# Five-stage transformer block: mixing, memory attention, neighbourhood attention and feed-forward layers

A Trainium2 kernel in Tile, and a series of changes to it. Each change is traced through the code, then its result is given.

The kernel runs `mix`, `memory`, `ffn1`, `neighbourhood` and `ffn2` over one 512-token sequence held feature-major in 128-partition tiles. Each projection splits both operands into an F32R high and low part, and TensorE accumulates three products per 128-row block in a PSUM bank. ScalarE and VectorE then evacuate, normalise and split the results, and GpSimd takes some of the elementwise work in SBUF. All SBUF and PSUM tiles come from tagged pools with fixed slot counts: such a tile takes its slot at its first write and gives it back after its last access, and the scheduler places the semaphores. In `neighbourhood`, the generator `fill` supplies projection and output work, and `pace` advances it between the attention steps of sixteen heads for as long as the amounts paid to `pace` exceed the costs that `fill` has yielded.

## The inputs

The reference program's inputs, by name, type and shape:

~~~text
x: float32 [1, 512, 1024]
mem: float32 [1, 256, 1024]
norm_mix: float32 [1, 1024]
w_in: float32 [1, 1024, 5120]
conv_w: float32 [1, 3, 512]
w_branch_a: float32 [1, 512, 1024]
w_branch_b: float32 [1, 512, 1024]
w_mix_out: float32 [1, 1024, 1024]
norm_mem_q: float32 [1, 1024]
norm_mem_kv: float32 [1, 1024]
w_mem_q: float32 [1, 1024, 1024]
w_mem_kv: float32 [1, 1024, 2048]
w_mem_o: float32 [1, 1024, 1024]
norm_ffn: float32 [1, 1024]
w_ffn_in: float32 [1, 1024, 5632]
w_ffn_out: float32 [1, 2816, 1024]
norm_final: float32 [1024]
c_2: float32 [1, 1024]
ctx_2: float32 [1, 256, 1024]
c_ctx_2: float32 [1024]
l0_w_mod_2: float32 [1024, 6144]
l0_b_mod_2: float32 [6144]
l0_norm1_2: float32 [1024]
l0_norm2_2: float32 [1024]
l0_na_w_qkv_2: float32 [1024, 3072]
l0_na_q_gain_2: float32 [64]
l0_na_k_gain_2: float32 [64]
l0_na_rpb_2: float32 [16, 15, 31]
l0_na_w_o_2: float32 [1024, 1024]
l0_ffn_w_up_2: float32 [1024, 5632]
l0_ffn_conv_w_2: float32 [3, 2816]
l0_ffn_conv_b_2: float32 [2816]
l0_ffn_w_down_2: float32 [2816, 1024]
l1_w_mod_2: float32 [1024, 6144]
l1_b_mod_2: float32 [6144]
l1_norm1_2: float32 [1024]
l1_norm2_2: float32 [1024]
l1_hy_w_in_2: float32 [1024, 3072]
l1_hy_b_in_2: float32 [3072]
l1_hy_short_w_2: float32 [3, 3072]
l1_hy_short_b_2: float32 [3072]
l1_hy_f_w1_2: float32 [33, 64]
l1_hy_f_b1_2: float32 [64]
l1_hy_f_w2_2: float32 [64, 64]
l1_hy_f_b2_2: float32 [64]
l1_hy_f_w3_2: float32 [64, 64]
l1_hy_f_b3_2: float32 [64]
l1_hy_f_wout_2: float32 [64, 2048]
l1_hy_f_freq_2: float32 [64]
l1_hy_d_bias_2: float32 [1024]
l1_hy_w_out_2: float32 [1024, 1024]
l1_hy_b_out_2: float32 [1024]
l1_ffn_w_up_2: float32 [1024, 5632]
l1_ffn_conv_w_2: float32 [3, 2816]
l1_ffn_conv_b_2: float32 [2816]
l1_ffn_w_down_2: float32 [2816, 1024]
~~~

## The kernel

This version passes the check below. Parts that the changes do not touch are left out, as marked.

~~~python
import contextlib
import numpy as np
import concourse.bacc as bacc
import concourse.bass as bass
import concourse.tile as tile
from concourse import mybir
from concourse.bass_utils import run_bass_kernel_spmd
F32 = mybir.dt.float32
F32R = mybir.dt.float32r
AF = mybir.ActivationFunctionType
ALU = mybir.AluOpType
AX = mybir.AxisListType
PSUM = bass.MemoryType.PSUM
D = 1024
KT = 8
T = 512
HID = 2816
NH = HID // 128
EPS = 1e-6
NEG = -1e30
VECS = [
    ("norm_mix", 8), ("norm_mem_q", 8), ("norm_mem_kv", 8), ("norm_ffn", 8), ("norm_final", 8),
    ("conv0", 4), ("conv1", 4), ("conv2", 4),
    ("norm1", 8), ("norm2", 8), ("c", 8), ("c_ctx", 8), ("b_mod", 48),
    ("qg", 1), ("kg", 1),
    ("cw0", 22), ("cw1", 22), ("cw2", 22), ("cb", 22),
]
VOFF = {}
_n = 0
for _name, _w in VECS:
    VOFF[_name] = (_n, _w)
    _n += _w
NVEC = _n
BANKS = {"lin": 3, "att": 4, "o": 1}
TAGS = {"x": 8, "mv": 16, "qk": 14, "v": 16, "A": 8, "P": 8, "pt": 6, "t": 9}
PACE = 2.29
PACE0 = 1.0
AHEAD = 3
LATE = 4
LAG = 2
STEP = 2
SB0 = 2.0
SB = 0.52
ADA_J = 2.6
ADA_M = 3.4
FILL = [("p", 1), ("p", 2), ("v", 1), ("p", 3), ("p", 4), ("v", 2), ("p", 5), ("p", 6), ("v", 3), ("p", 7)]
HIDDEN = ["qk"] * 7 + ["v"] * 4
def shape_constants():
    p = np.arange(128)
    ident = np.eye(128, dtype=np.float32)
    mean = np.full((128, 128), 1.0 / D, np.float32)
    block = np.where(p[:, None] // 64 == p[None, :] // 64, 1.0 / 64, 0.0).astype(np.float32)
    tri = np.where(p[:, None] >= p[None, :], -1.0, 0.0).astype(np.float32)
    neg = np.full((128, 128), -1.0, np.float32)
    emean = np.full((128, 128), EPS / D, np.float32)
    return np.concatenate([ident, mean, block, emean, tri, neg], axis=1)
def bias_index():
    pos = (np.arange(64) - 8) % 64
    queries = [np.arange(0, 16), np.arange(16, 32), np.arange(48, 64)]
    keys = [pos[0:32], pos[16:48], np.r_[pos[0:16], pos[48:64]]]
    blocks = []
    for qc, kc in zip(queries, keys):
        qc, kc = np.repeat(qc, 8)[:, None], np.repeat(kc, 8)[None, :]
        r = np.arange(8)
        qr, kr = np.tile(r, 16)[:, None], np.tile(r, 32)[None, :]
        start = np.clip(qc - 8, 0, 48)
        inside = (kc >= start) & (kc < start + 16)
        blocks.append(np.where(inside, (kr - qr + 7) * 31 + (kc - qc + 15), 15 * 31))
    return np.concatenate(blocks, axis=1)
def stationary(w):
    k, m = w.shape
    return w.reshape(k // 128, 128, m // 128, 128).transpose(2, 0, 1, 3)
def chunks(tiles):
    t = tiles.reshape(-1, 8, 128, 128)
    return np.ascontiguousarray(t.transpose(0, 2, 1, 3).reshape(-1, 128, 1024))
def moving(w, width, kper):
    k, m = w.shape
    t = w.reshape(k // (128 * kper), kper, 128, m // width, width).transpose(3, 0, 2, 1, 4)
    return np.ascontiguousarray(t.reshape(-1, 128, kper * width))
def feature_major(a):
    return np.ascontiguousarray(a.T.reshape(KT, 128, -1))
def layout(inp):
# ... lines 83 to 85 left out
    s_in = stationary(w_in)
    out["w_qk"] = chunks(np.stack([s_in[0:4], s_in[4:8]], axis=1))
    out["w_v"] = moving(w_in[:, 1024:1536], 512, 2)
    out["w_conv"] = chunks(np.stack([s_in[12:16], s_in[20:24], s_in[16:20]], axis=1))
# ... lines 90 to 97 left out
    def ffn_in(w):
        s = stationary(w)
        return chunks(np.stack([s[:NH], s[NH:]], axis=1))
    def ffn_out(w):
        s = stationary(w)
        return chunks(np.stack([s[:, :11], s[:, 11:]], axis=0))
# ... lines 104 to 131 left out
class Body:
    def __init__(self, tc, i, o, pools):
        self.tc, self.nc, self.i, self.o = tc, tc.nc, i, o
        self.cp, self.mp, self.wp, self.sp, self.pp, self.dp = pools
        self.turn = 0
        self.lin_tags = ["lin", "att"]
    def t(self, tag, dt=F32, cols=512):
        return self.mp.tile([128, cols], dt, tag=tag, bufs=TAGS[tag], padded_shape=[128, 512], name=tag)
    def small(self, cols):
        return self.sp.tile([128, cols], F32, tag="sm", bufs=24, padded_shape=[128, 8], name="sm")
    def bank(self, tag):
        return self.pp.tile([128, 512], F32, tag=tag, bufs=BANKS[tag], name=tag)
    def lin(self):
        self.turn += 1
        return self.bank(self.lin_tags[self.turn % len(self.lin_tags)])
    def att(self):
        return self.bank("att")
    def vec(self, name, j=0):
        a, w = VOFF[name]
        return self.V[:, a + j:a + j + 1]
    def mm(self, out, lhs, rhs, start, stop):
        return self.nc.tensor.matmul(out, lhs, rhs, start=start, stop=stop, skip_group_check=True)
    def chunk(self, src):
        nc = self.nc
        raw = self.wp.tile([128, 1024], F32, tag="raw", bufs=2, name="raw")
        nc.sync.dma_start(raw, src)
        wh = self.wp.tile([128, 1024], F32R, tag="wh", bufs=3, name="wh")
        nc.scalar.copy(wh, raw)
        wl = self.wp.tile([128, 1024], F32R, tag="wl", bufs=3, name="wl")
        nc.vector.tensor_sub(wl, raw, wh.bitcast(F32))
        return wh, wl
    def spread(self, src, tag):
        nc = self.nc
        raw = self.wp.tile([128, 1024], F32, tag="raw", bufs=2, name="raw")
        nc.sync.dma_start(raw, src)
        res = []
        for e in range(2):
            hi, lo = self.split(raw[:, e * 512:e * 512 + 512], tag)
            res += [(hi[:, s:s + 128], lo[:, s:s + 128]) for s in range(0, 512, 128)]
        return res
    def stream(self, name, ahead=False):
        src = self.i[name]
        state = {"c": -1, "w": None, "n": 0}
        if ahead:
            state["c"], state["w"] = 0, self.chunk(src[0])
        def nxt():
            c, off = divmod(state["n"], 8)
            if c != state["c"]:
                state["c"], state["w"] = c, self.chunk(src[c])
            state["n"] += 1
            s = slice(off * 128, off * 128 + 128)
            return state["w"][0][:, s], state["w"][1][:, s]
        return nxt
    def three(self, out, w, m, start, stop):
        (wh, wl), (mh, ml) = w, m
        self.mm(out, wh, mh, start, False)
        self.mm(out, wh, ml, False, False)
        self.mm(out, wl, mh, False, stop)
    def linear(self, nxt, mv, n=512):
        P = self.lin()
        for k in range(len(mv)):
            self.three(P[:, :n], nxt(), mv[k], k == 0, k == len(mv) - 1)
        return P
    def split(self, src, tag, n=512):
        nc = self.nc
        hi = self.t(tag, F32R, n)
        nc.scalar.copy(hi, src)
        lo = self.t(tag, F32R, n)
        nc.vector.tensor_sub(lo, src, hi.bitcast(F32))
        return hi, lo
    def split_scaled(self, src, col, tag, n=512):
        nc = self.nc
        hi = self.t(tag, F32R, n)
        nc.scalar.activation(hi, src, AF.Copy, scale=col)
        lo = self.t(tag, F32R, n)
        nc.vector.scalar_tensor_tensor(out=lo, in0=src, scalar=col, in1=hi.bitcast(F32),
                                       op0=ALU.mult, op1=ALU.subtract)
        return hi, lo
    def m2rstd(self, v, out, tmp, eps=EPS):
        nc = self.nc
        nc.scalar.activation(out, v, AF.Ln, bias=self.eps if eps == EPS else self.eps2)
        nc.scalar.activation(out, out, AF.Exp, scale=-0.5)
        last = nc.scalar.activation(tmp, out, AF.Square)
        nc.vector.scalar_tensor_tensor(out=tmp, in0=v, scalar=eps, in1=tmp, op0=ALU.add, op1=ALU.mult)
        nc.vector.scalar_tensor_tensor(out=out, in0=tmp, scalar=-3.0, in1=out, op0=ALU.add, op1=ALU.mult)
        return last
    def sumsq(self, tiles, n=512, cols=None):
        nc = self.nc
        acc = None
        for k, x in enumerate(tiles):
            q = self.t("t", F32, n)
            if cols is None:
                nc.scalar.activation(q, x, AF.Square)
            else:
                nc.scalar.activation(q, x, AF.Square, scale=cols(k))
            if acc is None:
                acc = q
            else:
                nc.vector.tensor_add(acc, acc, q)
        return acc
    def mean(self, acc, n=512):
        V = self.att()
        self.mm(V[:, :n], self.c_mean, acc, True, True)
        return V[:, :n]
    def rstd(self, v, n=512, tag="t", eps=EPS, last=False):
        nc = self.nc
        r = self.t(tag, F32, n)
        tmp = self.t("t", F32, n)
        norm = self.m2rstd(v, r, tmp, eps)
        nc.vector.tensor_scalar(r, r, -0.5, None, op0=ALU.mult)
        return (r, norm) if last else r
    def after(self, later, earlier):
        self.tc.add_manual_dep(later.ins, earlier.ins.name,
                               mybir.DependencyInfo(mybir.DependencyClass.NoSync, mybir.DependencyReason.DATA),
                               reason="table order")
    def tables(self):
        self.tc.keep_in_program_order(self.nc.scalar.preload_act_table_set("natural_log_exp_and_others"))
    def setup(self):
        nc, i = self.nc, self.i
        eps = self.cp.tile([128, 1], F32, name="eps")
        nc.vector.memset(eps, EPS)
        self.eps = eps
        start = self.cp.tile([128, 1], F32, name="start")
        nc.scalar.copy(start, eps)
        self.tables()
        self.V = self.cp.tile([128, NVEC], F32, name="V")
        nc.sync.dma_start(self.V, i["vec"])
        self.X = []
        for k in range(KT):
# ... lines 261 to 263 left out
            if k == 0:
                self.w_qk = self.stream("w_qk", True)
        eps2 = self.cp.tile([128, 1], F32, name="eps2")
        nc.vector.memset(eps2, EPS * EPS)
        self.eps2 = eps2
        ones = self.cp.tile([128, 1], F32, name="ones")
        nc.vector.memset(ones, 1.0)
        self.ones = ones
        g = self.cp.tile([128, 2], F32, name="g")
# ... lines 273 to 275 left out
        self.mods = self.cp.tile([128, 64], F32, name="mods")
    def constants(self):
        nc, i = self.nc, self.i
        C = self.cp.tile([128, 512], F32, name="C")
        nc.sync.dma_start(C, i["const"][:, 0:512])
        S = self.t("t", F32, 256)
        nc.sync.dma_start(S, i["const"][:, 512:768])
        self.ident, self.c_mean, self.c_block, self.c_emean = (C[:, j:j + 128] for j in range(0, 512, 128))
        R = self.cp.tile([128, 256], F32R, name="R")
        nc.scalar.copy(R, S)
        self.tri, self.neg = R[:, 0:128], R[:, 128:256]
    def adaln(self):
        nc = self.nc
        late = None
        for v in range(6):
            srcs = [(0, 0)] + ([(1, 48)] if v < 2 else [])
            for half in range(2):
                accs = [self.t("pt") for _ in srcs]
                for k in range(KT):
                    if k == LATE and late:
                        self.adaln_columns(*late)
                    w = self.t("t")
                    nc.sync.dma_start(w, self.i["w_mod"][v, k, :, half * 512:half * 512 + 512])
                    for (src, _), acc in zip(srcs, accs):
# ... lines 300 to 302 left out
                        else:
                            nc.vector.scalar_tensor_tensor(out=acc, in0=w, scalar=col, in1=acc,
                                                           op0=ALU.mult, op1=ALU.add)
                    yield 0.66 * len(srcs)
                late = v, half, srcs, accs
        self.adaln_columns(*late)
    def adaln_columns(self, v, half, srcs, accs):
        nc = self.nc
        b = VOFF["b_mod"][0] + v * 8 + half * 4
        for (src, off), acc in zip(srcs, accs):
            P = self.att()
            for j in range(4):
                nc.tensor.transpose(P[:, j * 128:j * 128 + 128], acc[:, j * 128:j * 128 + 128], self.ident)
            o = off + v * 8 + half * 4
            m = self.mods[:, o:o + 4]
            nc.vector.tensor_reduce(m, P.rearrange("p (j k) -> p j k", j=4), axis=AX.X, op=ALU.add)
            nc.vector.tensor_add(m, m, self.V[:, b:b + 4])
    def mod(self, v, k, ctx=False):
        o = (48 if ctx else 0) + v * 8 + k
        return self.mods[:, o:o + 1]
    def sb_scores(self, K, Q1, Q2, st):
        nc = self.nc
        st["z"], st["sp"] = [], []
        for parts in ([0], [1], [2, 3]):
# ... lines 327 to 346 left out
            for d, w in off:
                st["z"].append(z[:, d:d + w])
                st["sp"].append((hi[:, d:d + w], lo[:, d:d + w]))
            yield
    def causal(self, a):
        self.nc.gpsimd.affine_select(out=a, in_=a, pattern=[[1, 128]], compare_op=ALU.is_gt, fill=0.0, base=0,
                                     channel_multiplier=-1)
    def sb_values(self, h, st, oacc):
        nc = self.nc
        z, sp = st["z"], st["sp"]
        O = self.bank("o")
        parts = []
        def apply(kb):
            v = self.SV[kb][h // 4][:, (h % 4) * 128:(h % 4) * 128 + 128]
            for n, a in enumerate(parts[kb]):
                self.mm(O[:, kb * 128:512], v, a, kb == 0 and n == 0, n == 1)
        for kb in (3, 2, 1, 0):
            for kk in range(kb, 4):
# ... lines 365 to 368 left out
        for kb in (0, 1, 2, 3):
# ... lines 370 to 377 left out
            parts.append((hi, lo))
            yield
            if kb >= LAG:
                apply(kb - LAG)
        for kb in range(4 - LAG, 4):
            apply(kb)
            yield
        self.fold(O, oacc, h % 2)
    def fold(self, O, oacc, odd):
        nc = self.nc
        tmp = self.t("t")
        nc.scalar.copy(tmp[0:64], O[64:128])
        nc.vector.tensor_add(oacc[odd * 64:odd * 64 + 64], O[0:64], tmp[0:64])
    def stacks(self, hi, lo, n, tag, both):
        nc = self.nc
        res = []
        for e in range(2):
            s = slice(e * 64, e * 64 + 64)
            if both:
                a, b = self.t(tag, F32R, n), self.t(tag, F32R, n)
                for half in range(2):
                    d = slice(half * 64, half * 64 + 64)
                    nc.sync.dma_start(a[d].bitcast(F32), hi[s].bitcast(F32))
                    nc.sync.dma_start(b[d].bitcast(F32), lo[s].bitcast(F32))
                res.append((a, b))
            else:
                a = self.t(tag, F32R, n)
                nc.sync.dma_start(a[0:64].bitcast(F32), hi[s].bitcast(F32))
                nc.sync.dma_start(a[64:128].bitcast(F32), lo[s].bitcast(F32))
                res.append(a)
        return res
    def mix(self):
        nc, i = self.nc, self.i
        mv = [self.split_scaled(self.X[k], self.vec("norm_mix", k), "mv") for k in range(KT)]
        w_qk = self.w_qk
        self.lin_tags = ["lin"]
        def q_unit(dst, P=None):
            if P is None:
                P = self.linear(w_qk, mv)
            q = self.t("t")
            nc.vector.scalar_tensor_tensor(out=q, in0=P, scalar=0.125, in1=r, op0=ALU.mult, op1=ALU.mult)
            dst["q"] = self.stacks(*self.split(q, "t"), 512, "qk", True)
        def k_unit(dst, P=None):
            if P is None:
                P = self.linear(w_qk, mv)
            k = self.t("t")
            nc.vector.tensor_mul(k, P, r)
            dst["k"] = self.stacks(*self.split(k, "t"), 512, "qk", False)
        pairs = [{} for _ in range(4)]
        Pq = self.linear(w_qk, mv)
        Pk = self.linear(w_qk, mv)
        self.constants()
        wv = [self.chunk(i["w_v"][0])]
        r = self.rstd(self.mean(self.sumsq(self.X)))
        q_unit(pairs[0], Pq)
        k_unit(pairs[0], Pk)
        Pc = self.att()
        for tt in range(4):
            nc.tensor.transpose(Pc[:, tt * 128:tt * 128 + 128], r[:, tt * 128:tt * 128 + 128], self.ident)
        rc = self.small(4)
        nc.vector.tensor_copy(rc, Pc[:, 0:512:128])
        Ps = [self.bank(t) for t in ("lin", "att", "att", "att")]
        for c in range(4):
            wh, wl = wv.pop() if wv else self.chunk(i["w_v"][c])
            for kk in range(2):
                k = c * 2 + kk
                s = slice(kk * 512, kk * 512 + 512)
                for tt in range(4):
                    ts = slice(tt * 128, tt * 128 + 128)
                    self.three(Ps[tt], (mv[k][0][:, ts], mv[k][1][:, ts]), (wh[:, s], wl[:, s]), k == 0, k == 7)
        self.SV = []
        for tt in range(4):
            both = []
            for g in range(2):
                V = self.t("v", F32R)
# ... lines 453 to 463 left out
        def conv_units(j):
            P = self.linear(w_conv, mv)
            u = self.t("t")
            nc.vector.tensor_mul(u, P, r2)
            yield
            P = self.linear(w_conv, mv)
            nc.vector.tensor_mul(u, P, u)
# ... lines 471 to 474 left out
            nc.vector.scalar_tensor_tensor(out=y[:, 2:], in0=u[:, :510], scalar=self.vec("conv0", j),
                                           in1=y[:, 2:], op0=ALU.mult, op1=ALU.add)
            yield
            P = self.linear(w_conv, mv)
            nc.vector.tensor_mul(y, y, r)
            nc.vector.tensor_mul(y, P, y)
            yb.append(self.split(y, "x"))
            yield
        def fill_units():
            for pair in range(4):
                if pair < 3:
                    q_unit(pairs[pair + 1])
                    yield
                    k_unit(pairs[pair + 1])
                    yield
                yield from conv_units(pair)
                if pair < 3:
                    yield
            for j in range(KT):
                P = self.linear(w_gb, mv)
                m = self.t("A")
                nc.vector.tensor_mul(m, P, r)
                mb.append(m)
                yield
        fill = fill_units()
        oa = []
        state = {}
        def scores(h):
            p = pairs[h // 2]
            state[h] = {}
            return self.sb_scores(p["k"][h % 2], *p["q"][h % 2], state[h])
        for _ in scores(0):
            pass
        due = [0]
        def pace(n):
            due[0] += n
            while due[0] > 0 and next(fill, 0) is None:
                due[0] -= 1
        pace(SB0)
        for h in range(8):
            if h % 2 == 0:
                o = self.t("t")
            a = scores(h + 1) if h < 7 else iter(())
            for _ in self.sb_values(h, state.pop(h), o):
                next(a, None)
                pace(SB)
            for _ in a:
                pass
            if h % 2:
                oa.append(self.split(o, "v"))
        for _ in fill:
            pass
        self.lin_tags = ["lin", "att"]
        self.memory_norm()
        for j, m in enumerate(mb):
# ... lines 530 to 534 left out
        for j in range(KT):
            m = mb[j]
            P = self.linear(w_gate, yb)
            nc.vector.tensor_mul(m, P, m)
            P = self.linear(w_gate, mv)
# ... lines 540 to 542 left out
            P = self.linear(w_gate, oa)
# ... lines 544 to 552 left out
        for j in range(KT):
            P = self.linear(w_mix, merged)
            nc.vector.tensor_add(self.X[j], self.X[j], P)
    def memory_norm(self):
        nc, i = self.nc, self.i
        M = []
# ... lines 559 to 573 left out
            mm.append((hi2[:, s], lo2[:, s]))
        self.mem = mm
    def memory(self):
        self.tables()
        nc, i = self.nc, self.i
        mm = self.mem
        w_k = self.stream("w_mem_k")
        K = []
        for j in range(KT):
            P = self.linear(w_k, mm, 256)[:, :256]
            if j % 2 == 0:
                hi2, lo2 = self.t("v", F32R), self.t("v", F32R)
            s = slice(j % 2 * 256, j % 2 * 256 + 256)
            nc.scalar.copy(hi2[:, s], P)
            nc.vector.tensor_sub(lo2[:, s], P, hi2[:, s].bitcast(F32))
            K.append((hi2[:, s], lo2[:, s]))
        MV = [[None] * 2 for _ in range(2)]
        for half in range(2):
            Ps = [self.lin() for _ in range(2)]
            for c in range(4):
                wh, wl = self.chunk(i["w_mem_v"][half * 4 + c])
                for kk in range(2):
                    k = c * 2 + kk
                    s = slice(kk * 512, kk * 512 + 512)
                    for tt in range(2):
                        ts = slice(tt * 128, tt * 128 + 128)
                        self.three(Ps[tt], (mm[k][0][:, ts], mm[k][1][:, ts]), (wh[:, s], wl[:, s]), k == 0, k == 7)
            for tt in range(2):
                MV[tt][half] = self.split(Ps[tt], "v")
        xq = [self.split_scaled(self.X[k], self.vec("norm_mem_q", k), "mv") for k in range(KT)]
        r = self.rstd(self.mean(self.sumsq(self.X)))
        w_q = self.stream("w_mem_q")
        os_ = []
        qs_, Pr_ = {}, {}
        def query(h):
            q = []
            for d in range(2):
                P = self.linear(w_q, xq)
                t = self.t("t")
                nc.vector.scalar_tensor_tensor(out=t, in0=P, scalar=0.0625, in1=r, op0=ALU.mult, op1=ALU.mult)
                q.append(self.split(t, "qk"))
            qs_[h] = q
        def scores(h):
            q = qs_.pop(h)
            S = [self.att(), self.att()]
            for qb in range(4):
                dst = S[qb // 2][:, qb % 2 * 256:qb % 2 * 256 + 256]
                qs = slice(qb * 128, qb * 128 + 128)
                for d in range(2):
                    self.three(dst, (q[d][0][:, qs], q[d][1][:, qs]), K[h * 2 + d], d == 0, d == 1)
            Pr = []
            for b in range(2):
                m = self.small(2)
                nc.vector.tensor_reduce(m, S[b].rearrange("p (a k) -> p a k", a=2), axis=AX.X, op=ALU.max)
                nc.vector.tensor_scalar(m, m, -1.0, None, op0=ALU.mult)
                p = self.t("P")
                ss = self.small(2)
                for a in range(2):
                    s = slice(a * 256, a * 256 + 256)
                    nc.scalar.activation(p[:, s], S[b][:, s], AF.Exp, bias=m[:, a:a + 1],
                                         accum_out=ss[:, a:a + 1])
                nc.vector.reciprocal(ss, ss)
                for a in range(2):
                    s = slice(a * 256, a * 256 + 256)
                    nc.vector.tensor_scalar(p[:, s], p[:, s], ss[:, a:a + 1], None, op0=ALU.mult)
                Pr.append(p)
            Pr_[h] = Pr
        def values(h):
            Pr = Pr_.pop(h)
            PT = []
            for kt in range(2):
                P = self.att()
# ... lines 646 to 650 left out
            for d in range(2):
                P = self.att()
                for kt in range(2):
                    c0 = h % 2 * 256 + d * 128
                    vh, vl = MV[kt][h // 2]
                    self.three(P, (vh[:, c0:c0 + 128], vl[:, c0:c0 + 128]), PT[kt], kt == 0, kt == 1)
                os_.append(self.split(P, "A" if h < 2 else "qk"))
        self.lin_tags = ["lin"]
        query(0)
        query(1)
        for h in range(4):
            scores(h)
            if h < 2:
                query(h + 2)
            if h:
                values(h - 1)
        values(3)
        self.lin_tags = ["lin", "att"]
        w_o = self.stream("w_mem_o")
        for j in range(KT):
            P = self.linear(w_o, os_)
            nc.vector.tensor_add(self.X[j], self.X[j], P)
    def ffn1(self):
# ... lines 674 to 677 left out
        self.silu_c = self.cp.tile([128, 16], F32, name="silu_c")
# ... lines 679 to 683 left out
        def pace(us):
            due[0] += us
            while due[0] > 0:
                due[0] -= next(ada, due[0])
        for half in range(2):
            hid = []
            for j in range(11):
                tag = HIDDEN[j]
                P = self.linear(w_i, xf)
# ... lines 693 to 695 left out
                P = self.linear(w_i, xf)
# ... lines 697 to 700 left out
            if half:
                for _ in ada:
                    pass
                self.tables()
                acc, acc2 = self.t("pt"), self.t("pt")
            for m in range(KT):
                P = self.linear(w_o, hid)
# ... lines 708 to 721 left out
    def context(self):
        self.tables()
        nc, i = self.nc, self.i
        scale1 = self.cp.tile([128, 16], F32, name="scale1")
# ... lines 726 to 752 left out
    def neighbourhood(self):
# ... lines 754 to 756 left out
        def group_weights(g):
            return self.chunk(i["w_nv"][g * 2]), self.chunk(i["w_nv"][g * 2 + 1])
        w_qk = self.stream("w_nqk")
        pairs = [{} for _ in range(8)]
        groups = [{} for _ in range(4)]
        groups[0]["w"] = group_weights(0)
        pairs[0]["w"] = [w_qk() for _ in range(KT)]
        V = self.att()
        self.mm(V, self.c_mean, self.acc2, True, False)
        self.mm(V, self.c_emean, self.acc, False, True)
        r1 = self.t("t")
        self.m2rstd(V, r1, self.t("t"), EPS * EPS)
        hn = []
        scaled = {}
        for k in range(1, KT, 2):
            scaled[k] = self.t("P")
            nc.scalar.activation(scaled[k], self.X[k], AF.Copy, scale=scale1[:, k:k + 1])
        for k in range(KT):
            t = self.t("t")
            for c0, c1 in ((0, 56), (56, 64)):
                j0 = (c0 + 8) % 64
                tv = t[:, j0 * 8:(j0 + c1 - c0) * 8].rearrange("p (c r) -> p c r", r=8)
                xv, rv = (a.rearrange("p (r c) -> p c r", r=8)[:, c0:c1] for a in (scaled.get(k, self.X[k]), r1))
                if k in scaled:
                    nc.gpsimd.tensor_mul(tv, xv, rv)
                else:
                    nc.vector.scalar_tensor_tensor(out=tv, in0=xv, scalar=scale1[:, k:k + 1], in1=rv,
                                                   op0=ALU.mult, op1=ALU.mult)
            hi, lo = self.t("mv", F32R), self.t("mv", F32R)
            nc.scalar.activation(hi, t, AF.Identity, bias=self.mod(0, k))
            nc.vector.scalar_tensor_tensor(out=lo, in0=t, scalar=self.mod(0, k), in1=hi.bitcast(F32),
                                           op0=ALU.add, op1=ALU.subtract)
            hn.append((hi, lo))
        def headnorm(P, n, gcol, turn=0):
            a, b = self.t("t", F32, n), self.t("t", F32, n)
            nc.scalar.activation(a, P[:, :n], AF.Square)
            V = self.att()[:, :n]
            self.mm(V, self.c_block, a, True, True)
            self.m2rstd(V, b, a)
            for d0, d1, s0 in ((0, n - turn, turn), (n - turn, n, 0))[:2 if turn else 1]:
                nc.vector.scalar_tensor_tensor(out=a[:, d0:d1], in0=P[:, s0:s0 + d1 - d0], scalar=gcol,
                                               in1=b[:, s0:s0 + d1 - d0], op0=ALU.mult, op1=ALU.mult)
            return self.split(a, "t", n)
        def weights():
            return [w_qk() for _ in range(KT)]
        def kc_unit(p):
            P = self.lin()
            for k in range(KT):
                self.three(P[:, :256], p["w"][k], hc[k], k == 0, k == KT - 1)
                if k % STEP == 1:
                    yield 0.36 * STEP
            hi, lo = headnorm(P, 256, self.kg)
            c2 = self.t("qk", F32R)
            p["c"] = [c2[:, 0:256], c2[:, 256:512]]
            for e in range(2):
                s = slice(e * 64, e * 64 + 64)
                nc.sync.dma_start(p["c"][e][0:64].bitcast(F32), hi[s].bitcast(F32))
                nc.sync.dma_start(p["c"][e][64:128].bitcast(F32), lo[s].bitcast(F32))
        def k_unit(p):
            P = self.lin()
            for k in range(KT):
                self.three(P, p["w"][k], hn[k], k == 0, k == KT - 1)
                if k % STEP == 1:
                    yield 0.72 * STEP
            p["k"] = self.stacks(*headnorm(P, 512, self.kg), 512, "qk", False)
        def q_unit(p):
            P = self.lin()
            for k in range(KT):
                self.three(P, w_qk(), hn[k], k == 0, k == KT - 1)
                if k % STEP == 1:
                    yield 0.72 * STEP
            p["q"] = self.stacks(*headnorm(P, 512, self.qg, 64), 512, "qk", True)
        def v_unit(g, n):
            d = groups[g]
            if n == 0:
                if "w" not in d:
                    d["w"] = group_weights(g)
                d["v"] = []
            src, tt = (hc, n) if n < 2 else (hn, n - 2)
            P = self.lin()[:, 0:256]
            ts = slice(tt * 128, tt * 128 + 128)
            for k in range(KT):
                w = d["w"][k // 4]
                s = slice(k % 4 * 256, k % 4 * 256 + 256)
                self.three(P, (src[k][0][:, ts], src[k][1][:, ts]), (w[0][:, s], w[1][:, s]), k == 0, k == 7)
                if k % STEP == 1:
                    yield 0.33 * STEP
            V = self.t("v", F32R)
            v4 = V.rearrange("p (h two d) -> p h two d", h=4, two=2)
            sv = P.rearrange("p (h d) -> p h d", h=4)
            nc.scalar.copy(v4[:, :, 0, :], sv)
            nc.vector.tensor_sub(v4[:, :, 1, :], sv, v4[:, :, 0, :].bitcast(F32))
            d["v"].append(V)
        def outer(a):
            return a.rearrange("p (a s) -> p a s", s=128)[:, 0:4:3, :]
        def soft(h, st):
            p = pairs[h // 2]
            (Q1, Q2), K, KC = p["q"][h % 2], p["k"][h % 2], p["c"][h % 2]
            b01 = self.t("v")
            nc.sync.dma_start(b01, i["bias"][h, :, 0:512])
            b3 = self.t("v", F32, 256)
            nc.sync.dma_start(b3, i["bias"][h, :, 512:768])
            bias = [b01[:, 0:256], b01[:, 256:512], b01[:, 256:512], b3]
            m, nm, mc, ss = (self.small(4) for _ in range(4))
            st["P"] = []
            for b in range(4):
                A = self.att()
                keys = K[:, b * 128:b * 128 + 256] if b < 3 else outer(K)
                for dst, kv in ((A[:, 256:512], KC), (A[:, 0:256], keys)):
                    self.mm(dst, Q1[:, b * 128:b * 128 + 128], kv, True, False)
                    self.mm(dst, Q2[:, b * 128:b * 128 + 128], kv, False, True)
                mb, mcb, nmb, sb = (x[:, b:b + 1] for x in (m, mc, nm, ss))
                nc.vector.tensor_reduce(mcb, A[:, 256:512], axis=AX.X, op=ALU.max)
                nc.vector.tensor_tensor_reduce(out=A[:, 0:256], in0=A[:, 0:256], in1=bias[b], op0=ALU.add,
                                               op1=ALU.max, scale=1.0, scalar=mcb, accum_out=mb)
                nc.vector.tensor_scalar(nmb, mb, -1.0, None, op0=ALU.mult)
                P = self.t("P")
                nc.scalar.activation(P, A, AF.Exp, bias=nmb, accum_out=sb)
                nc.vector.reciprocal(sb, sb)
                nc.vector.tensor_scalar(P, P, sb, None, op0=ALU.mult)
                st["P"].append(P)
                yield
        def apply(h, st, oacc):
            P0, P1, P2, P3 = st["P"]
            V = groups[h // 4]["v"]
            def c(p, j):
                return p[:, j * 128:j * 128 + 128]
            O = self.bank("o")
            plan = [
                ([c(p, 2) for p in st["P"]], [(V[0], O, 0)]),
                ([c(p, 3) for p in st["P"]], [(V[1], O, 0)]),
                ([c(P0, 0), c(P3, 0), c(P0, 1), c(P1, 0)], [(V[2], outer(O), 0), (V[3], O[:, 0:256], 256)]),
                ([c(P1, 1), c(P2, 0), c(P2, 1), c(P3, 1)], [(V[4], O[:, 128:384], 0), (V[5], O[:, 256:512], 256)]),
            ]
            first, late = True, None
            for part in plan + [None]:
                if part:
                    P = self.att()
                    for j, a in enumerate(part[0]):
                        nc.tensor.transpose(P[:, j * 128:j * 128 + 128], a, self.ident)
                    done = (self.split(P, "pt"), part[1])
                if late:
                    pt, uses = late
                    n = 512 // len(uses)
                    for v, dst, p0 in uses:
                        v = v[:, (h % 4) * 128:(h % 4) * 128 + 128]
                        for a in pt:
                            self.mm(dst, v, a[:, p0:p0 + n], first, False)
                            first = False
                late = done
                if part:
                    yield
            self.fold(O, oacc, h % 2)
            yield
        for unit in (v_unit(0, 0), v_unit(0, 1), kc_unit(pairs[0]), v_unit(0, 2), v_unit(0, 3), v_unit(0, 4),
                     v_unit(0, 5), k_unit(pairs[0]), q_unit(pairs[0])):
            for _ in unit:
                pass
        self.lin_tags = ["lin"]
        rf = self.rstd(self.mean(self.acc))
        spill = self.dp.tile([KT, 128, 512], F32, name="spill")
        for k in range(KT):
            nc.scalar.activation(self.X[k], self.X[k], AF.Copy, scale=self.vec("norm_final", k))
            nc.gpsimd.tensor_mul(self.X[k], self.X[k], rf)
            nc.sync.dma_start(spill[k], self.X[k])
        def pair_units(pair):
            p = pairs[pair]
            p["w"] = weights()
            yield from kc_unit(p)
            yield from k_unit(p)
            yield from q_unit(p)
        def group_units(g):
            for n in range(6):
                yield from v_unit(g, n)
        w_o = self.stream("w_no")
        os_, heads = [], []
        self.X = []
        def out_units():
            while len(os_) < 6:
                if len(heads) > len(os_):
                    os_.append(self.split(heads[len(os_)], "mv"))
                else:
                    yield 0.7
            for j in range(KT):
                x = self.t("x")
                nc.sync.dma_start(x, spill[j])
                self.X.append(x)
                P = self.lin()
                for k in range(6):
                    self.three(P, w_o(), os_[k], k == 0, k == 5)
                    yield 0.65
                self.residual(P, j, slice(0, 64))
        def fill_units():
            for kind, n in FILL:
                yield from (pair_units if kind == "p" else group_units)(n)
            yield from out_units()
        fill = fill_units()
        state = {}
        due = [0.0]
        def pace(us):
            due[0] += us
            while due[0] > 0:
                cost = next(fill, None)
                if cost is None:
                    break
                due[0] -= cost
        def start(h):
            state[h] = {}
            return soft(h, state[h])
        for _ in start(0):
            pace(PACE0)
        for h in range(16):
            if h % 2 == 0:
                o = self.t("x")
            a = start(h + 1) if h < 15 else iter(())
            for _ in apply(h, state.pop(h), o):
                next(a, None)
                pace(PACE)
            for _ in a:
                pass
            if h % 2:
                heads.append(o)
        for _ in fill:
            pass
        os_ = [self.split(o, "mv") for o in heads[6:]]
        self.lin_tags = ["lin", "att"]
        w = self.spread(i["w_no"][6], "qk") + self.spread(i["w_no"][7], "qk")
        self.w_last, self.o_last = w, os_
    def residual(self, P, j, cols):
        xv = self.X[j].rearrange("p (r c) -> p c r", r=8)[:, cols]
        self.nc.vector.scalar_tensor_tensor(out=xv, in0=P.rearrange("p (c r) -> p c r", r=8), scalar=self.mod(2, j),
                                            in1=xv, op0=ALU.mult, op1=ALU.add)
    def half(self, a, h):
        return a.rearrange("p (r c) -> p r c", r=8)[:, :, h * 32:h * 32 + 32]
    def rows(self, a):
        return a.rearrange("p (r c) -> p r c", r=8)
    def ffn2(self):
        nc = self.nc
        scale2 = self.cp.tile([128, 8], F32, name="scale2")
# ... lines 996 to 1000 left out
        w_i, w_o = self.stream("w_f2i"), self.stream("w_f2o")
        first = [([w_i() for _ in range(KT)], self.lin()) for _ in range(AHEAD)]
        def begin(n, h):
            w, P = first[n]
            for k in range(KT):
                self.three(self.half(P, h), w[k], [self.half(a, h) for a in hf[k]], k == 0, k == KT - 1)
        def project(h):
            s = slice(h * 256, h * 256 + 256)
            acc = [self.t("pt", F32, 256) for _ in range(2)]
            for n, j in enumerate(range(KT) if h == 0 else (4, 5, 6, 7, 0, 1, 2, 3)):
                P = self.lin()[:, 0:256]
                for k in range(2):
                    self.three(P, self.w_last[j * 2 + k], [o[:, s] for o in self.o_last[k]], k == 0, k == 1)
                self.residual(P, j, slice(h * 32, h * 32 + 32))
                q = acc[n] if n < 2 else self.t("t", F32, 256)
                nc.scalar.activation(self.rows(q), self.half(self.X[j], h), AF.Square)
                if n > 1:
                    (nc.gpsimd if n % 2 else nc.vector).tensor_add(acc[n % 2], acc[n % 2], q)
                yield
            V = self.att()[:, 0:256]
            for n in range(2):
# ... lines 1022 to 1024 left out
        def normalise(h):
            r = norms[h]
            for k in range(KT):
# ... lines 1028 to 1037 left out
                nc.vector.scalar_tensor_tensor(out=lo, in0=tv, scalar=self.mod(3, k), in1=hi.bitcast(F32),
                                               op0=ALU.add, op1=ALU.subtract)
                yield
        norms = []
        for _ in project(0):
            pass
        a = normalise(0)
        for _ in project(1):
            next(a)
        for _ in a:
            pass
        for n in range(AHEAD):
            begin(n, 0)
        for _ in normalise(1):
            pass
        for n in range(AHEAD):
            begin(n, 1)
        first = [P for _, P in first]
        for half in range(2):
            hid = []
            for jj in range(11):
                j = half * 11 + jj
                A, P = (first.pop(0) if first else self.linear(w_i, hf) for _ in range(2))
# ... lines 1061 to 1069 left out
            for m in range(KT):
                P = self.linear(w_o, hid)
# ... lines 1072 to 1075 left out
def body(tc, nc, i, o, stages=("mix", "memory", "ffn1", "neighbourhood", "ffn2")):
    with contextlib.ExitStack() as st:
        pools = [st.enter_context(tc.tile_pool(name=n, bufs=1)) for n in ("cp", "mp", "wp", "sp")]
        pools.append(st.enter_context(tc.tile_pool(name="pp", bufs=1, space=PSUM)))
        pools.append(st.enter_context(tc.tile_pool(name="dp", bufs=1, space=bass.MemoryType.DRAM)))
        b = Body(tc, i, o, pools)
        b.setup()
        for s in stages:
            getattr(b, s)()
        if stages[-1] != "ffn2":
            for k in range(KT):
                nc.sync.dma_start(o["y"][k], b.X[k])
def kernel(**inputs):
    arrays = layout(inputs)
    nc = bacc.Bacc("TRN2", target_bir_lowering=False, num_devices=1)
    i = {n: nc.dram_tensor(n, a.shape, mybir.dt.from_np(a.dtype), kind="ExternalInput").ap()
         for n, a in arrays.items()}
    o = {"y": nc.dram_tensor("y", (KT, 128, T), F32, kind="ExternalOutput").ap()}
    with tile.TileContext(nc) as tc:
        body(tc, nc, i, o)
    r = run_bass_kernel_spmd(nc, [arrays], core_ids=[0])
    y = np.asarray(r.results[0]["y"])
    return np.ascontiguousarray(y.reshape(D, T).T).reshape(1, T, D)
~~~

## The check

Each version is built for the chip and then run in the instruction-level simulator with its race detector on. The run must end, and the outputs must be finite and agree with the reference within bounds. A version can fail by a data race (a PSUM bank conflict among them), a semaphore race, a deadlock, NaN or inf, wrong values, a read of memory that it has not written, or a refusal by the build. The simulator fills memory that was never written with NaN and refuses most reads of bytes that still belong to an earlier tile. Tile gives a tile its slot at its first write; tiles of one tag take their slots in the order in which the code first writes them, while other ready work may be reordered; a deadlock over slots is found when the kernel is built.

## Change 1, to the kernel above

~~~diff
--- before.py
+++ after.py
@@ -33,12 +33,12 @@
 NVEC = _n
 BANKS = {"lin": 3, "att": 4, "o": 1}
 TAGS = {"x": 8, "mv": 16, "qk": 14, "v": 16, "A": 8, "P": 8, "pt": 6, "t": 9}
-PACE = 2.29
+PACE = 2.35
 PACE0 = 1.0
 AHEAD = 3
 LATE = 4
 LAG = 2
-STEP = 2
+STEP = 4
 SB0 = 2.0
 SB = 0.52
 ADA_J = 2.6
@@ -803,7 +803,7 @@
             P = self.lin()
             for k in range(KT):
                 self.three(P[:, :256], p["w"][k], hc[k], k == 0, k == KT - 1)
-                if k % STEP == 1:
+                if k % STEP == STEP - 1 and k < KT - 1:
                     yield 0.36 * STEP
             hi, lo = headnorm(P, 256, self.kg)
             c2 = self.t("qk", F32R)
@@ -816,16 +816,18 @@
             P = self.lin()
             for k in range(KT):
                 self.three(P, p["w"][k], hn[k], k == 0, k == KT - 1)
-                if k % STEP == 1:
+                if k % STEP == STEP - 1 and k < KT - 1:
                     yield 0.72 * STEP
             p["k"] = self.stacks(*headnorm(P, 512, self.kg), 512, "qk", False)
+            yield 0.72 * STEP
         def q_unit(p):
             P = self.lin()
             for k in range(KT):
                 self.three(P, w_qk(), hn[k], k == 0, k == KT - 1)
-                if k % STEP == 1:
+                if k % STEP == STEP - 1 and k < KT - 1:
                     yield 0.72 * STEP
             p["q"] = self.stacks(*headnorm(P, 512, self.qg, 64), 512, "qk", True)
+            yield 0.72 * STEP
         def v_unit(g, n):
             d = groups[g]
             if n == 0:
@@ -839,7 +841,7 @@
                 w = d["w"][k // 4]
                 s = slice(k % 4 * 256, k % 4 * 256 + 256)
                 self.three(P, (src[k][0][:, ts], src[k][1][:, ts]), (w[0][:, s], w[1][:, s]), k == 0, k == 7)
-                if k % STEP == 1:
+                if k % STEP == STEP - 1 and k < KT - 1:
                     yield 0.33 * STEP
             V = self.t("v", F32R)
             v4 = V.rearrange("p (h two d) -> p h two d", h=4, two=2)
@@ -847,6 +849,7 @@
             nc.scalar.copy(v4[:, :, 0, :], sv)
             nc.vector.tensor_sub(v4[:, :, 1, :], sv, v4[:, :, 0, :].bitcast(F32))
             d["v"].append(V)
+            yield 0.33 * STEP
         def outer(a):
             return a.rearrange("p (a s) -> p a s", s=128)[:, 0:4:3, :]
         def soft(h, st):
~~~

The change sets `STEP` to 4 and `PACE` to 2.35, and moves the last yield of `k_unit`, `q_unit` and `v_unit` past their final writes, while `kc_unit` keeps only its middle yield. Two things are to be checked: whether `pairs[h // 2]` holds its `c`, `k` and `q` before `soft` reads them, and whether a tag `x` slot can come free for the last `o` given the tiles `out_units` writes before it.

A pair costs 1.44 + 5.76 + 5.76 = 12.96 and a group 6 · 2.64 = 15.84. `p["c"]` is written in the step that starts `k_unit`, and `p["q"]` before the last yield of `q_unit`. Pair 1 is complete once 10.08 is charged, and `soft(2)` starts with 4 + 5 · 2.35 = 15.75 paid. Pair 7 needs 135.36 against 156.75, and every pair between has more room than pair 1. The reads are covered.

`FILL` totals 7 · 12.96 + 3 · 15.84 = 138.24, which is passed in head 11 with five `heads`. Ten yields of 0.7 pass before the sixth, giving 145.24. Each output tile costs 3.9, so `X[7]` is loaded at 172.54. `fold` of head 14 first writes the last `o` after 74 calls of `pace(PACE)`, with 177.9 paid.

`X[0]` to `X[7]` therefore take all 8 slots of tag `x` first, since the `o` of heads 12 and 13 gives its slot back once it is split. Each waits for `residual` in `project`, which needs `o_last[1]`, the split of the last `o`. The `o` waits for one of their slots, and the circle closes.

Verdict: it deadlocks.

Result: the version deadlocked.

~~~text
DeadlockException: Deadlock detected!
Tile wh_12000 (needed by I-12001, InstTensorCopy from kernel.py::159) is waiting for a slot of tag 'wh' (without tag= or offset=, a tile's tag is its name) of pool 'wp' (bufs=3); all of that tag's slots are held by wh_11560, wh_11567, wh_11574.
Tile x_11299 (needed by I-11458, InstTensorTensor from kernel.py::390) is waiting for a slot of tag 'x' (without tag= or offset=, a tile's tag is its name) of pool 'mp' (bufs=8); all of that tag's slots are held by x_10952, x_11003, x_11079, x_11144, x_11189, x_11265, x_11331, x_11382.
Tile lin_11643 (needed by I-11644, InstMatmult from kernel.py::153) is waiting for a slot of tag 'lin' (without tag= or offset=, a tile's tag is its name) of pool 'pp' (bufs=3); all of that tag's slots are held by lin_11581, lin_11599, lin_11621.
[cut]
~~~

## Change 2, to the kernel above

~~~diff
--- before.py
+++ after.py
@@ -33,12 +33,12 @@
 NVEC = _n
 BANKS = {"lin": 3, "att": 4, "o": 1}
 TAGS = {"x": 8, "mv": 16, "qk": 14, "v": 16, "A": 8, "P": 8, "pt": 6, "t": 9}
-PACE = 2.29
+PACE = 2.35
 PACE0 = 1.0
 AHEAD = 3
 LATE = 4
 LAG = 2
-STEP = 2
+STEP = 4
 SB0 = 2.0
 SB = 0.52
 ADA_J = 2.6
@@ -803,7 +803,7 @@
             P = self.lin()
             for k in range(KT):
                 self.three(P[:, :256], p["w"][k], hc[k], k == 0, k == KT - 1)
-                if k % STEP == 1:
+                if k % STEP == STEP - 1 and k < KT - 1:
                     yield 0.36 * STEP
             hi, lo = headnorm(P, 256, self.kg)
             c2 = self.t("qk", F32R)
@@ -812,20 +812,23 @@
                 s = slice(e * 64, e * 64 + 64)
                 nc.sync.dma_start(p["c"][e][0:64].bitcast(F32), hi[s].bitcast(F32))
                 nc.sync.dma_start(p["c"][e][64:128].bitcast(F32), lo[s].bitcast(F32))
+            yield 0.36 * STEP
         def k_unit(p):
             P = self.lin()
             for k in range(KT):
                 self.three(P, p["w"][k], hn[k], k == 0, k == KT - 1)
-                if k % STEP == 1:
+                if k % STEP == STEP - 1 and k < KT - 1:
                     yield 0.72 * STEP
             p["k"] = self.stacks(*headnorm(P, 512, self.kg), 512, "qk", False)
+            yield 0.72 * STEP
         def q_unit(p):
             P = self.lin()
             for k in range(KT):
                 self.three(P, w_qk(), hn[k], k == 0, k == KT - 1)
-                if k % STEP == 1:
+                if k % STEP == STEP - 1 and k < KT - 1:
                     yield 0.72 * STEP
             p["q"] = self.stacks(*headnorm(P, 512, self.qg, 64), 512, "qk", True)
+            yield 0.72 * STEP
         def v_unit(g, n):
             d = groups[g]
             if n == 0:
@@ -839,7 +842,7 @@
                 w = d["w"][k // 4]
                 s = slice(k % 4 * 256, k % 4 * 256 + 256)
                 self.three(P, (src[k][0][:, ts], src[k][1][:, ts]), (w[0][:, s], w[1][:, s]), k == 0, k == 7)
-                if k % STEP == 1:
+                if k % STEP == STEP - 1 and k < KT - 1:
                     yield 0.33 * STEP
             V = self.t("v", F32R)
             v4 = V.rearrange("p (h two d) -> p h two d", h=4, two=2)
@@ -847,6 +850,7 @@
             nc.scalar.copy(v4[:, :, 0, :], sv)
             nc.vector.tensor_sub(v4[:, :, 1, :], sv, v4[:, :, 0, :].bitcast(F32))
             d["v"].append(V)
+            yield 0.33 * STEP
         def outer(a):
             return a.rearrange("p (a s) -> p a s", s=128)[:, 0:4:3, :]
         def soft(h, st):
~~~

The change sets `STEP` to 4 and `PACE` to 2.35, and gives all four projection units one middle yield and one yield after their last writes. Two things are to be checked: whether the tag `x` tiles that `out_units` writes before the last `o` leave that `o` a slot, and whether `groups[h // 4]["v"]` holds six tiles before `apply` indexes it.

A pair costs 2.88 + 5.76 + 5.76 = 14.4 and a group 15.84, so `FILL` totals 148.32. It is passed at the 62nd `pace(PACE)`, after the sixth entry of `heads` at the 60th, so `out_units` yields no 0.7. Each output tile costs 6 · 0.65 = 3.9, and `nc.sync.dma_start(x, spill[j])` for `j` = 7 is reached at 148.32 + 27.3 = 175.62. The last `o` is first written by `fold` of head 14, after 74 calls, with 4 + 74 · 2.35 = 177.9 paid.

All eight loads thus precede that write, and `X[0]` to `X[7]` hold the 8 slots of tag `x`. None can be released before `residual` in `project`. Its `P` reads `self.o_last[k]` for both `k`, and `o_last[1]` is the split of the last `o`. That `o` has no slot, so each side waits for the other.

`apply` first indexes groups 1, 2 and 3 with 51, 98 and 145 paid. Their sixth tiles are appended at 43.32, 87.96 and 132.6, so this place holds, but the build stops in tag `x`.

Verdict: it deadlocks.

Result: the version deadlocked.

~~~text
DeadlockException: Deadlock detected!
Tile x_11281 (needed by I-11451, InstTensorTensor from kernel.py::390) is waiting for a slot of tag 'x' (without tag= or offset=, a tile's tag is its name) of pool 'mp' (bufs=8); all of that tag's slots are held by x_10975, x_11051, x_11086, x_11167, x_11237, x_11272, x_11354, x_11430.
Tile wh_12000 (needed by I-12001, InstTensorCopy from kernel.py::159) is waiting for a slot of tag 'wh' (without tag= or offset=, a tile's tag is its name) of pool 'wp' (bufs=3); all of that tag's slots are held by wh_11560, wh_11567, wh_11574.
Tile o_11459 (needed by I-11478, InstMatmult from kernel.py::153) is waiting for a slot of tag 'o' (without tag= or offset=, a tile's tag is its name) of pool 'pp' (bufs=1); all of that tag's slots are held by o_11282.
[cut]
~~~

## Change 3, to the kernel above

~~~diff
--- before.py
+++ after.py
@@ -33,12 +33,12 @@
 NVEC = _n
 BANKS = {"lin": 3, "att": 4, "o": 1}
 TAGS = {"x": 8, "mv": 16, "qk": 14, "v": 16, "A": 8, "P": 8, "pt": 6, "t": 9}
-PACE = 2.29
-PACE0 = 1.0
+PACE = 2.2
+PACE0 = 2.0
 AHEAD = 3
 LATE = 4
 LAG = 2
-STEP = 2
+STEP = 4
 SB0 = 2.0
 SB = 0.52
 ADA_J = 2.6
@@ -803,7 +803,7 @@
             P = self.lin()
             for k in range(KT):
                 self.three(P[:, :256], p["w"][k], hc[k], k == 0, k == KT - 1)
-                if k % STEP == 1:
+                if k % STEP == STEP - 1 and k < KT - 1:
                     yield 0.36 * STEP
             hi, lo = headnorm(P, 256, self.kg)
             c2 = self.t("qk", F32R)
@@ -812,20 +812,23 @@
                 s = slice(e * 64, e * 64 + 64)
                 nc.sync.dma_start(p["c"][e][0:64].bitcast(F32), hi[s].bitcast(F32))
                 nc.sync.dma_start(p["c"][e][64:128].bitcast(F32), lo[s].bitcast(F32))
+            yield 0.36 * STEP
         def k_unit(p):
             P = self.lin()
             for k in range(KT):
                 self.three(P, p["w"][k], hn[k], k == 0, k == KT - 1)
-                if k % STEP == 1:
+                if k % STEP == STEP - 1 and k < KT - 1:
                     yield 0.72 * STEP
             p["k"] = self.stacks(*headnorm(P, 512, self.kg), 512, "qk", False)
+            yield 0.72 * STEP
         def q_unit(p):
             P = self.lin()
             for k in range(KT):
                 self.three(P, w_qk(), hn[k], k == 0, k == KT - 1)
-                if k % STEP == 1:
+                if k % STEP == STEP - 1 and k < KT - 1:
                     yield 0.72 * STEP
             p["q"] = self.stacks(*headnorm(P, 512, self.qg, 64), 512, "qk", True)
+            yield 0.72 * STEP
         def v_unit(g, n):
             d = groups[g]
             if n == 0:
@@ -839,7 +842,7 @@
                 w = d["w"][k // 4]
                 s = slice(k % 4 * 256, k % 4 * 256 + 256)
                 self.three(P, (src[k][0][:, ts], src[k][1][:, ts]), (w[0][:, s], w[1][:, s]), k == 0, k == 7)
-                if k % STEP == 1:
+                if k % STEP == STEP - 1 and k < KT - 1:
                     yield 0.33 * STEP
             V = self.t("v", F32R)
             v4 = V.rearrange("p (h two d) -> p h two d", h=4, two=2)
@@ -847,6 +850,7 @@
             nc.scalar.copy(v4[:, :, 0, :], sv)
             nc.vector.tensor_sub(v4[:, :, 1, :], sv, v4[:, :, 0, :].bitcast(F32))
             d["v"].append(V)
+            yield 0.33 * STEP
         def outer(a):
             return a.rearrange("p (a s) -> p a s", s=128)[:, 0:4:3, :]
         def soft(h, st):
~~~

The change sets `STEP` to 4, `PACE` to 2.2 and `PACE0` to 2.0, and gives each projection unit one middle yield and one yield after its last writes. Two things are to be checked: whether each pair and group is complete in `pairs` and `groups` before `soft` and `apply` read it, and whether the last `o` is first written while tag `x` can still give it a slot.

Pairs cost 14.4 and groups 15.84, and each `q` and sixth `V` is stored before its unit's last yield. Pairs 1 to 7 are complete once 11.52, 25.92, 56.16, 70.56, 100.8, 115.2 and 145.44 are charged. `soft` first reads them with 19, 41, 63, 85, 107, 129 and 151 paid. Groups 1 to 3 are complete at 43.32, 87.96 and 132.6, and `apply` starts on them with 52, 96 and 140 paid. Every entry exists before its read.

`FILL` totals 148.32, passed at call 64 of `pace(PACE)`, when `heads` already has six entries. `fold` of head 14 follows call 74, with 8 + 74 · 2.2 = 170.8 paid. At 3.9 per output tile, `X[5]` is loaded at 167.82 and `X[6]` not before 171.72.

Six `X` tiles, the `o` of heads 12 and 13 and the last `o` make exactly 8 slots. `X[6]` and `X[7]` follow into the slots of those two `o` tiles. Their splits read no `X` and bring tag `mv` to 12 + 4 = 16 tiles, its full count, with `hn` already dead.

Verdict: it passes the check.

Result: the version passed the check.

## Change 4, to the kernel above

~~~diff
--- before.py
+++ after.py
@@ -33,14 +33,13 @@
 NVEC = _n
 BANKS = {"lin": 3, "att": 4, "o": 1}
 TAGS = {"x": 8, "mv": 16, "qk": 14, "v": 16, "A": 8, "P": 8, "pt": 6, "t": 9}
-PACE = 2.29
-PACE0 = 1.0
+PACE = 2.2
+PACE0 = 2.0
 AHEAD = 3
 LATE = 4
 LAG = 2
-STEP = 2
-SB0 = 2.0
-SB = 0.52
+SB0 = 2.3
+SB = 0.5
 ADA_J = 2.6
 ADA_M = 3.4
 FILL = [("p", 1), ("p", 2), ("v", 1), ("p", 3), ("p", 4), ("v", 2), ("p", 5), ("p", 6), ("v", 3), ("p", 7)]
@@ -803,8 +802,6 @@
             P = self.lin()
             for k in range(KT):
                 self.three(P[:, :256], p["w"][k], hc[k], k == 0, k == KT - 1)
-                if k % STEP == 1:
-                    yield 0.36 * STEP
             hi, lo = headnorm(P, 256, self.kg)
             c2 = self.t("qk", F32R)
             p["c"] = [c2[:, 0:256], c2[:, 256:512]]
@@ -816,15 +813,9 @@
             P = self.lin()
             for k in range(KT):
                 self.three(P, p["w"][k], hn[k], k == 0, k == KT - 1)
-                if k % STEP == 1:
-                    yield 0.72 * STEP
             p["k"] = self.stacks(*headnorm(P, 512, self.kg), 512, "qk", False)
         def q_unit(p):
-            P = self.lin()
-            for k in range(KT):
-                self.three(P, w_qk(), hn[k], k == 0, k == KT - 1)
-                if k % STEP == 1:
-                    yield 0.72 * STEP
+            P = self.linear(w_qk, hn)
             p["q"] = self.stacks(*headnorm(P, 512, self.qg, 64), 512, "qk", True)
         def v_unit(g, n):
             d = groups[g]
@@ -839,8 +830,6 @@
                 w = d["w"][k // 4]
                 s = slice(k % 4 * 256, k % 4 * 256 + 256)
                 self.three(P, (src[k][0][:, ts], src[k][1][:, ts]), (w[0][:, s], w[1][:, s]), k == 0, k == 7)
-                if k % STEP == 1:
-                    yield 0.33 * STEP
             V = self.t("v", F32R)
             v4 = V.rearrange("p (h two d) -> p h two d", h=4, two=2)
             sv = P.rearrange("p (h d) -> p h d", h=4)
@@ -908,10 +897,13 @@
                     yield
             self.fold(O, oacc, h % 2)
             yield
-        for unit in (v_unit(0, 0), v_unit(0, 1), kc_unit(pairs[0]), v_unit(0, 2), v_unit(0, 3), v_unit(0, 4),
-                     v_unit(0, 5), k_unit(pairs[0]), q_unit(pairs[0])):
-            for _ in unit:
-                pass
+        v_unit(0, 0)
+        v_unit(0, 1)
+        kc_unit(pairs[0])
+        for n in range(2, 6):
+            v_unit(0, n)
+        k_unit(pairs[0])
+        q_unit(pairs[0])
         self.lin_tags = ["lin"]
         rf = self.rstd(self.mean(self.acc))
         spill = self.dp.tile([KT, 128, 512], F32, name="spill")
@@ -922,12 +914,16 @@
         def pair_units(pair):
             p = pairs[pair]
             p["w"] = weights()
-            yield from kc_unit(p)
-            yield from k_unit(p)
-            yield from q_unit(p)
+            kc_unit(p)
+            yield 3.0
+            k_unit(p)
+            yield 6.0
+            q_unit(p)
+            yield 6.0
         def group_units(g):
             for n in range(6):
-                yield from v_unit(g, n)
+                v_unit(g, n)
+                yield 2.6
         w_o = self.stream("w_no")
         os_, heads = [], []
         self.X = []
~~~

The change turns the four projection units into plain functions, moves their yields with flat costs into `pair_units` and `group_units`, and retunes `PACE`, `PACE0`, `SB0` and `SB`. Two things are to be checked: whether every unit's body runs before `soft` or `apply` reads its entries in `pairs` and `groups`, and whether the `x` tiles of `out_units` leave a slot for the last `o`.

The unit bodies now contain no `yield`, so each call runs its writes at once, and the cost is yielded afterwards. A pair costs 15 and a group 15.6. Pairs 1 to 7 are stored once 9, 24, 54.6, 69.6, 100.2, 115.2 and 145.8 are charged; `soft` first reads them with 19, 41, 63, 85, 107, 129 and 151 paid. Groups 1 to 3 are full at 43, 88.6 and 134.2, and `apply` starts on them at 52, 96 and 140. Pair 0 and group 0 are built by direct calls.

`FILL` totals 151.8, passed at call 66 of `pace(PACE)`, after six entries are in `heads`. At `fold` of head 14, 8 + 74 · 2.2 = 170.8 is paid. `X[4]` is loaded at 167.4 and `X[5]` not before 171.3. Five `X` tiles and two `o` tiles use 7 of 8 slots, so the last `o` gets one. `X[5]` takes the eighth, and `X[6]` and `X[7]` follow into the slots of the two `o` tiles once these are split.

In `mix`, `pace(SB0)` with 2.3 runs three items of `fill`; the first two are `q_unit` and `k_unit` of pair 1, ready for `scores(2)`.

Verdict: it passes the check.

Result: the version passed the check.

## Change 5, on top of change 4

~~~diff
--- before.py
+++ after.py
@@ -33,13 +33,13 @@
 NVEC = _n
 BANKS = {"lin": 3, "att": 4, "o": 1}
 TAGS = {"x": 8, "mv": 16, "qk": 14, "v": 16, "A": 8, "P": 8, "pt": 6, "t": 9}
-PACE = 2.2
-PACE0 = 2.0
+PACE = 2.29
+PACE0 = 1.0
 AHEAD = 3
 LATE = 4
 LAG = 2
-SB0 = 2.3
-SB = 0.5
+SB0 = 2.0
+SB = 0.52
 ADA_J = 2.6
 ADA_M = 3.4
 FILL = [("p", 1), ("p", 2), ("v", 1), ("p", 3), ("p", 4), ("v", 2), ("p", 5), ("p", 6), ("v", 3), ("p", 7)]
@@ -603,10 +603,10 @@
         r = self.rstd(self.mean(self.sumsq(self.X)))
         w_q = self.stream("w_mem_q")
         os_ = []
-        qs_, Pr_ = {}, {}
-        def query(h):
-            q = []
-            for d in range(2):
+        qs_, Pr_, PT_ = {}, {}, {}
+        def query(h, part=range(2)):
+            q = qs_.setdefault(h, [])
+            for d in part:
                 P = self.linear(w_q, xq)
                 t = self.t("t")
                 nc.vector.scalar_tensor_tensor(out=t, in0=P, scalar=0.0625, in1=r, op0=ALU.mult, op1=ALU.mult)
~~~

The change retunes `PACE`, `PACE0`, `SB0` and `SB`, adds an unused `PT_`, and lets `query` append a chosen part of a head to a list kept in `qs_`. Two things are to be checked: whether `qs_[h]` holds exactly the two splits in order of `d` when `scores` pops it, and whether `fill` completes each pair and group before `soft` and `apply` read them.

`query` is called once per head: 0 and 1 before the loop, then `query(h + 2)` for `h` = 0 and 1, each with the default `range(2)`, which can be iterated again on every call. `qs_.setdefault(h, [])` therefore starts empty and receives the splits for `d` = 0 and 1 in that order. `scores(h)` pops the list after its only `query`, and the instructions keep their order.

Pairs cost 15 and groups 15.6. Pairs 1 to 7 are stored at 9, 24, 54.6, 69.6, 100.2, 115.2 and 145.8; `soft` reads them with 15.45, 38.35, 61.25, 84.15, 107.05, 129.95 and 152.85 paid. Groups are full at 43, 88.6 and 134.2, against 49.8, 95.6 and 141.4 when `apply` starts.

Tag `x` also holds. `FILL` ends at 151.8, with six `heads` present, and 4 + 74 · 2.29 = 173.46 is paid before `fold` of head 14. `X[5]` is loaded at 171.3 and `X[6]` not before 175.2. Six `X` tiles and two `o` tiles fill 8 slots exactly, and `X[6]` and `X[7]` follow into the slots of the two `o` tiles once these are split. In `mix`, `pace(SB0)` still runs both units of pair 1.

Verdict: it passes the check.

Result: the version passed the check.

## Change 6, on top of change 3

~~~diff
--- before.py
+++ after.py
@@ -33,8 +33,8 @@
 NVEC = _n
 BANKS = {"lin": 3, "att": 4, "o": 1}
 TAGS = {"x": 8, "mv": 16, "qk": 14, "v": 16, "A": 8, "P": 8, "pt": 6, "t": 9}
-PACE = 2.2
-PACE0 = 2.0
+PACE = 2.35
+PACE0 = 1.0
 AHEAD = 3
 LATE = 4
 LAG = 2
@@ -850,7 +850,6 @@
             nc.scalar.copy(v4[:, :, 0, :], sv)
             nc.vector.tensor_sub(v4[:, :, 1, :], sv, v4[:, :, 0, :].bitcast(F32))
             d["v"].append(V)
-            yield 0.33 * STEP
         def outer(a):
             return a.rearrange("p (a s) -> p a s", s=128)[:, 0:4:3, :]
         def soft(h, st):
~~~

The change sets `PACE` to 2.35 and `PACE0` to 1.0, and removes the yield that ended `v_unit`, so each call charges only its middle yield. Two things are to be checked: whether the sixth tile is appended to `d["v"]` before `apply` reads that group, and whether `out_units` writes few enough tag `x` tiles before the last `o` for that `o` to get a slot.

`v_unit` now charges only 1.32, so a group costs 7.92 while a pair costs 14.4. The sixth `d["v"].append(V)` runs in the step after that unit's middle yield, when 36.72, 73.44 and 110.16 are charged for groups 1 to 3. `apply` starts on them with 4 + 20 · 2.35 = 51, then 98 and 145 paid, so the lists hold six tiles.

`FILL` totals 7 · 14.4 + 3 · 7.92 = 124.56, passed at call 52 of `pace(PACE)`, in head 10, with five entries in `heads`. `out_units` charges 0.7 per yield until the sixth arrives after call 60, where 145 is paid. That takes 30 yields and brings the charge to 145.56. Output tiles cost 3.9 each, so `X[7]` is loaded at 172.86. `fold` of head 14 writes the last `o` with 177.9 paid.

All 8 slots of tag `x` then belong to `X[0]` to `X[7]`. They stay live until `residual` in `project`, whose matmuls read `o_last[1]`. That is split from the last `o`, which waits for one of those slots, so nothing can advance.

Verdict: it deadlocks.

Result: the version deadlocked.

~~~text
DeadlockException: Deadlock detected!
Tile lin_11643 (needed by I-11644, InstMatmult from kernel.py::153) is waiting for a slot of tag 'lin' (without tag= or offset=, a tile's tag is its name) of pool 'pp' (bufs=3); all of that tag's slots are held by lin_11581, lin_11599, lin_11621.
Tile x_11299 (needed by I-11458, InstTensorTensor from kernel.py::390) is waiting for a slot of tag 'x' (without tag= or offset=, a tile's tag is its name) of pool 'mp' (bufs=8); all of that tag's slots are held by x_10952, x_11003, x_11079, x_11144, x_11189, x_11265, x_11331, x_11382.
Tile o_11459 (needed by I-11478, InstMatmult from kernel.py::153) is waiting for a slot of tag 'o' (without tag= or offset=, a tile's tag is its name) of pool 'pp' (bufs=1); all of that tag's slots are held by o_11300.
[cut]
~~~
